# A change to a kernel

A Trainium2 kernel in Tile. Each change is traced through the code before it is run; then its result is given, and at the end why.

## The inputs

From the reference program:

~~~python
D_MODEL = 1024
BATCH = 1
SEQ = 1024
DEPTH = 1
D_MIX = 1024
HG_HEADS = 4
HG_KDIM = 128
HG_VDIM = 128
HG_WIDTH = HG_HEADS * HG_VDIM
HG_CHUNK = 64
SW_HEADS = 4
SW_HDIM = 64
SW_WIDTH = SW_HEADS * SW_HDIM
SW_PATTERNS = ((128, 1), (512, 4), (2048, 16))
SW_BLOCK = 128
RK_HEADS = 4
RK_HDIM = 64
RK_WIDTH = RK_HEADS * RK_HDIM
RK_DECAY_LORA = 64
RK_AAA_LORA = 64
RK_MV_LORA = 32
RK_GATE_LORA = 128
RK_GN_EPS = 64e-5
HG_IN = 4 * HG_WIDTH
SW_IN = 3 * SW_WIDTH
RK_IN = 3 * RK_WIDTH + RK_DECAY_LORA + RK_AAA_LORA + RK_GATE_LORA
N_IN = HG_IN + SW_IN + RK_IN
D_FF = 2816
CONV_W = 3
PLE_DIM = 256
NORM_EPS = 1e-6
kernel_name = 'hymba_style_hgrn2_dilated_rwkv7_hybrid'
~~~

The reference program's inputs, by name, type and shape:

~~~text
x: float32 [1, 1024, 1024]
p: float32 [1, 1, 1024, 256]
w_in: float32 [1, 1024, 3840]
w_out: float32 [1, 1024, 1024]
norm_mix_g: float32 [1, 1024]
norm_ffn_g: float32 [1, 1024]
norm_ple_g: float32 [1, 1024]
final_norm_g: float32 [1024]
hgrn_lower_bounds: float32 [1, 512]
hgrn_gnorm_g: float32 [1, 512]
rwkv_mu: float32 [1, 1024]
rwkv_w0: float32 [1, 256]
rwkv_w2: float32 [1, 64, 256]
rwkv_a0: float32 [1, 256]
rwkv_a2: float32 [1, 64, 256]
rwkv_g2: float32 [1, 128, 256]
rwkv_k_k: float32 [1, 256]
rwkv_k_a: float32 [1, 256]
rwkv_r_k: float32 [1, 4, 64]
rwkv_ln_w: float32 [1, 256]
rwkv_ln_b: float32 [1, 256]
rwkv_v0: float32 [0, 256]
rwkv_v1: float32 [0, 256, 32]
rwkv_v2: float32 [0, 32, 256]
ffn_up: float32 [1, 1024, 5632]
ffn_conv_w: float32 [1, 3, 5632]
ffn_conv_b: float32 [1, 5632]
ffn_down: float32 [1, 2816, 1024]
ple_proj: float32 [1, 256, 1024]
ple_gate: float32 [1, 1024, 1024]
~~~

## The kernel

This version passes the check below. Parts that the changes do not touch are left out, as marked.

~~~python
import math
from contextlib import ExitStack
from itertools import chain
import numpy as np
import concourse.bass as bass
import concourse.tile as tile
from concourse import mybir
F32 = mybir.dt.float32
F32R = mybir.dt.float32r
U8 = mybir.dt.uint8
AF = mybir.ActivationFunctionType
ALU = mybir.AluOpType
AX = mybir.AxisListType
PSUM = bass.MemoryType.PSUM
P = 128
T = 1024
HT = 512
ND = 8
# ... lines 19 to 37 left out
    same = (pp // 64) == (ff // 64)
# ... lines 39 to 55 left out
def interleave(order, streams):
    live = dict(streams)
    while live:
        for s in order:
            if s in live and next(live[s], STOP) is STOP:
                del live[s]
def handover(a, b, steps=14):
# ... lines 63 to 65 left out
    for i, _ in enumerate(b):
# ... lines 67 to 71 left out
class Trunk:
# ... lines 73 to 77 left out
    def nm(self, s):
        self.uid += 1
        return f"{s}_{self.uid}"
    def load_w(self, src):
        nc = self.nc
        raw = self.wpool.tile([P, 1024], F32, tag="wraw", name=self.nm("wraw"), bufs=2)
        nc.sync.dma_start(raw, src)
        return self.split_w(raw)
    WB = 6
    def split2(self, src, eng):
        nc = self.nc
        hi = self.wpool.tile([P, HT], F32R, tag="whi", name=self.nm("whi"), bufs=self.WB)
        self.cast = nc.scalar.copy(hi, src).ins
        lo = self.wpool.tile([P, HT], F32R, tag="wlo", name=self.nm("wlo"), bufs=self.WB)
        eng.tensor_tensor(lo, src, hi.bitcast(F32), ALU.subtract)
        return hi, lo
    def split_w(self, raw):
        parts = []
        for b in (0, 1):
            self.uid += 1
            parts.append(self.split2(raw[:, b * HT:(b + 1) * HT], self.nc.gpsimd if self.uid % 2 else self.nc.vector))
        def w(k):
            hi, lo = parts[k // 4]
            s = slice((k % 4) * P, (k % 4 + 1) * P)
            return hi[:, s], lo[:, s]
        return w
    def mm3(self, ps, w, x, first, last, halves=(0, 1)):
# ... lines 105 to 112 left out
    def dense(self, ps, w, X, ks, halves=(0, 1)):
        ks = list(range(ks)) if isinstance(ks, int) else ks
        for k in ks:
            self.mm3(ps, w(k), X[k], k == ks[0], k == ks[-1], halves)
    def xall(self):
        X = [({}, {}) for _ in range(ND)]
        for h in (1, 0):
            for k in range(ND):
                X[k][0][h] = self.xpool[h].tile([P, HT], F32R, tag=f"xh{k}", name=self.nm("xh"), bufs=1)
                X[k][1][h] = self.xpool[h].tile([P, HT], F32R, tag=f"xl{k}", name=self.nm("xl"), bufs=1)
        return X
    def split_x(self, dst, hf, src, alt=0):
        nc = self.nc
        hi, lo = dst
        nc.scalar.copy(hi[hf], src)
        eng = nc.gpsimd if alt else nc.vector
        eng.tensor_tensor(lo[hf], src, hi[hf].bitcast(F32), ALU.subtract)
    def rstd_bcast(self, acc, scale, eps, mxp):
        nc = self.nc
        ps, pb = mxp if isinstance(mxp, (tuple, list)) else (mxp.tile([P, n], F32, tag="mx", name=self.nm("ps_ss")) for n in (4, HT))
        return self.rstd_spread(self.rstd(ps, (acc,), scale, eps), pb)
    def rstd(self, ps, accs, scale=1.0 / 1024, eps=EPS, wait=False):
        steps = self.rstd_steps(ps, accs, scale, eps)
        return steps if wait else list(steps)[-1]
    def rstd_steps(self, ps, accs, scale, eps):
        nc = self.nc
        for i, acc in enumerate(accs):
# ... lines 140 to 145 left out
            if i == 0:
                r = self.spool.tile([P, n], F32, tag="rst", name=self.nm("rst"), bufs=2)
                nc.vector.tensor_scalar(r, pi, scale, eps, ALU.mult, ALU.add)
            else:
                nc.vector.scalar_tensor_tensor(r, pi, scale, r, ALU.mult, ALU.add)
# ... lines 151 to 153 left out
    def rstd_spread(self, r2, pb):
        nc = self.nc
        for tb in range(r2.shape[1]):
            nc.tensor.matmul(pb[:, tb * P:(tb + 1) * P], r2[:, tb:tb + 1].broadcast_to([P, P]), self.ident,
                             start=True, stop=True, is_transpose=True)
        return pb
    def spread2(self, pb, r, n):
        for tb in range(n):
            for h in (0, 1):
                self.nc.tensor.matmul(pb[64 * h:64 * h + 64, tb * P:(tb + 1) * P],
                                      r[:, 2 * tb + h:2 * tb + h + 1].broadcast_to([P, 64]), self.ident,
                                      start=True, stop=True)
    def sq_acc(self, acc, src, first):
        nc = self.nc
        if first:
            nc.scalar.activation(acc, src, AF.Square)
        else:
            t = self.spool.tile([P, HT], F32, tag="sqt", name=self.nm("sqt"), bufs=2)
            nc.scalar.activation(t, src, AF.Square)
            nc.vector.tensor_tensor(acc, acc, t, ALU.add)
    def norm_apply(self, pb, h, g0, hf, X, pool=None):
        nc = self.nc
        for k in range(ND):
            t = (pool or self.spool).tile([P, HT], F32, tag="sqt", name=self.nm("nrm"), bufs=4 if pool else 2)
            nc.vector.scalar_tensor_tensor(t, h(k), self.par[:, g0 + k:g0 + k + 1], pb, ALU.mult, ALU.mult)
            self.split_x(X[k], hf, t, alt=k % 2)
    def build(self):
        tc, nc = self.tc, self.nc
        with ExitStack() as st:
# ... lines 183 to 194 left out
            with tc.tile_pool(name="keep", bufs=1) as keep:
# ... lines 196 to 204 left out
            self.pxp = emb.enter_context(self.pool("px", side="right"))
# ... lines 206 to 219 left out
    def pool(self, name, **kw):
        return self.tc.tile_pool(name=name, reuse_waits="tile", **{"bufs": 1, **kw})
    def slot(self, s):
        return self.slots.tile([P, T], F32, tag="slot", name=self.nm(s), bufs=self.NSLOT)
    def setup(self):
# ... lines 225 to 228 left out
        self.ident = self.cst[:, CC_ID:CC_ID + P]
        self.bone = self.cst[:, CC_BONE:CC_BONE + P]
        self.msk = self.cst[:, CC_MSK:CC_MSK + P].rearrange("p (m i) -> p m i", i=64)
        self.id64 = self.cst[:, CC_I64:CC_I64 + 64]
# ... lines 233 to 254 left out
    def proj(self, j):
        ps = self.early.pop(j, None)
        if ps is None:
            w = self.load_w(self.a["w_in"][j])
            ps = self.dps.tile([P, T], F32, tag="dp", name=self.nm("dp"))
            self.dense({0: ps[:, :HT], 1: ps[:, HT:]}, w, self.X, ND)
        return ps
    def scale(self, ps, r):
        self.nc.vector.tensor_tensor(ps, ps, r, ALU.mult)
    def phase_mix(self):
        nc, tc = self.nc, self.tc
        self.mix_norm()
        with tc.tile_pool(name="slots", bufs=1) as slots:
            self.slots, self.NSLOT = slots, 8
# ... lines 269 to 272 left out
        with tc.tile_pool(name="hg", bufs=1) as slots, tc.tile_pool(name="sw", bufs=1) as sp:
            self.slots, self.NSLOT = slots, 11
# ... lines 275 to 285 left out
    def mix_norm(self):
        nc = self.nc
        X = self.xall()
        self.X = X
        self.R = self.keep.tile([P, T], F32, name="rstd")
        g = self.par[:, PC_MIX:PC_MIX + ND]
        halves = [slice(hf * HT, (hf + 1) * HT) for hf in (0, 1)]
        self.ps0 = ExitStack()
        ps0 = self.ps0.enter_context(self.pool("ps0", space=PSUM))
        with self.tc.tile_pool(name="st", bufs=1) as sp:
# ... lines 296 to 299 left out
            xT = self.a["xT"].rearrange("(a two) p t -> a p two t", two=2)
            raws = {}
            for hf, sl in enumerate(halves):
# ... lines 303 to 310 left out
            for hf, sl in enumerate(halves):
                acc = sp.tile([P, HT], F32, tag="sacc", name=self.nm("acc"), bufs=2)
                for k in range(ND):
                    x = xs[hf][k // 2][:, k % 2, :]
                    hi, lo = X[k][0][hf], X[k][1][hf]
                    nc.scalar.activation(hi, x, AF.Copy, scale=g[:, k:k + 1])
                    nc.vector.scalar_tensor_tensor(lo, x, g[:, k:k + 1], hi.bitcast(F32), ALU.mult, ALU.subtract)
                    for j in (0, 1):
                        self.mm3({hf: self.early[j][:, sl]}, w[j](k), X[k], k == 0, k == ND - 1, (hf,))
# ... lines 320 to 328 left out
                self.dense({hf: self.early[2][:, sl]}, w[2], X, ND, halves=(hf,))
    def project_rest(self, js):
        nc = self.nc
        w = None
        for i, j in enumerate(js):
# ... lines 334 to 336 left out
            for k in range(ND):
                self.mm3({0: ps[:, :HT], 1: ps[:, HT:]}, w(k), self.X[k], k == 0, k == ND - 1)
# ... lines 339 to 354 left out
    def finish(self, kind, dst, src, r):
        if kind == 2:
            self.nc.vector.tensor_tensor(dst, src, r, ALU.mult)
        else:
            self.scale(src, r)
            self.nc.scalar.activation(dst, src, AF.Sigmoid)
        if kind in (1, 3):
            self.nc.vector.tensor_tensor(dst, dst, src, ALU.mult)
    def project_late(self, js):
        nc = self.nc
        for j in js:
# ... lines 366 to 370 left out
            for hf in (0, 1):
                ps = self.mxp.tile([P, HT], F32, tag="mx", name=self.nm("zp"))
                self.dense({hf: ps}, w, self.X, ND, halves=(hf,))
                dst = slice((hf ^ turn) * HT, ((hf ^ turn) + 1) * HT)
# ... lines 375 to 387 left out
    def mix_in(self, j, ti, name, slot=None):
        nc = self.nc
        ps = self.proj(j)
        self.scale(ps, self.R)
        t = (slot or self.slot)(name)
        nc.scalar.activation(t, ps, AF.Copy, scale=self.omm[:, ti:ti + 1])
        nc.vector.scalar_tensor_tensor(t[:, 1:], ps[:, :T - 1], self.par[:, PC_MU + ti:PC_MU + ti + 1],
                                       t[:, 1:], ALU.mult, ALU.add)
        return t
    def rwkv(self):
        nc, tc = self.nc, self.tc
        lt = self.mix_in(0, 6, "lora")
        nc.scalar.activation(lt[0:64, :], lt[0:64, :], AF.Tanh)
        sg = self.mix_in(1, 7, "sg")
        nc.scalar.activation(sg, sg, AF.Sigmoid)
        self.z = {}
        js = iter((*range(8, 16), 24, 25, 26, 16, 17, 20, 21, 19, 23, 27, 28, 29, 18, 22))
        for p in (0, 1):
            d = {}
            with tc.tile_pool(name=f"pre{p}", bufs=1) as tp:
                self.rwkv_prep(p, tp, lt, d)
                self.rwkv_inverse(p, tp, d)
            lead, n = self.FILL[p]
            fill = self.project_rest([next(js) for _ in range(n)])
            for _ in range(8 * lead):
                next(fill)
            with tc.tile_pool(name=f"rk{p}", bufs=1) as rp:
                self.rwkv_main(p, rp, sg, d, fill)
            self.rwkv_norm(p, sg, d, 1, fill)
            for _ in fill:
                pass
        self.rest = list(js)
    FILL = (5, 10), (4, 8)
    def rwkv_prep(self, p, tp, lt, d):
        nc, par = self.nc, self.par
        def tr(name):
            return tp.tile([P, T], F32, tag="tr", name=self.nm(name), bufs=8)
        def col(c):
            return par[:, c + p:c + p + 1]
        k = self.mix_in(2 + 3 * p, 2 + p, "k", tr)
        if p == 0:
            self.load_masks(tp)
            self.ps0.close()
            self.mxp = self.psm.enter_context(self.pool("mx", bufs=4, space=PSUM))
        mxp = self.mxp
        sq = tr("kksq")
        nc.scalar.activation(sq, k, AF.Square, scale=col(PC_KK))
        pss = mxp.tile([P, 16], F32, tag="mx", name=self.nm("kks"))
        for tb in range(8):
            nc.tensor.matmul(pss[:, 2 * tb:2 * tb + 2], sq[:, tb * P:(tb + 1) * P], self.bone2, start=True, stop=True)
        r1 = self.spool.tile([P, 16], F32, tag="kr1", name=self.nm("kr1"), bufs=1)
        nc.vector.tensor_scalar(r1, pss, 1e-24, None, ALU.max)
        r2 = self.spool.tile([P, 16], F32, tag="kr2", name=self.nm("kr2"), bufs=1)
        nc.gpsimd.tensor_tensor(r2, r1, self.mhalf, ALU.pow)
        w, a = tr("w"), tr("a")
        for hf in (0, 1):
            sl = slice(hf * HT, (hf + 1) * HT)
            ps = mxp.tile([P, HT], F32, tag="mx", name=self.nm("lo"))
            nc.tensor.matmul(ps, par[0:64, PC_LORA + p * P:PC_LORA + (p + 1) * P], lt[0:64, sl], start=True, stop=True)
            nc.scalar.activation(w[:, sl], ps, AF.Sigmoid, bias=col(PC_W0))
            ps = mxp.tile([P, HT], F32, tag="mx", name=self.nm("lo"))
            nc.tensor.matmul(ps, par[64:128, PC_LORA + p * P:PC_LORA + (p + 1) * P], lt[64:128, sl], start=True, stop=True)
            nc.scalar.activation(a[:, sl], ps, AF.Sigmoid, bias=col(PC_A0))
        nc.scalar.activation(w, w, AF.Exp, scale=-EXP_M05)
        dz = tr("dz")
        w3 = w.rearrange("p (c i) -> p c i", i=64)
        dz3 = dz.rearrange("p (c i) -> p c i", i=64)
        nc.gpsimd.memset(dz, 0.0)
        nc.vector.tensor_copy(dz3[:, :, 0:1], w3[:, :, 0:1])
        nc.vector.memset(w3[:, :, 0:1], 0.0)
        gam = tr("gam")
        nc.vector.tensor_tensor_scan(gam, w, dz, 0.0, ALU.mult, ALU.add)
        ig = tr("ig")
        for hf in (0, 1):
            nc.vector.reciprocal(ig[:, hf * HT:(hf + 1) * HT], gam[:, hf * HT:(hf + 1) * HT])
        ai = tr("ai")
        nc.vector.tensor_tensor(ai, a, ig, ALU.mult)
        r = self.mix_in(3 + 3 * p, 0 + p, "r", tr)
        kkn = tr("kkn")
        for hf in (0, 1):
            sl = slice(hf * HT, (hf + 1) * HT)
# ... lines 469 to 489 stand in the diff
        bv = self.slot("bv")
        prod = tr("prod")
        nc.vector.scalar_tensor_tensor(prod, r, col(PC_RK), k, ALU.mult, ALU.mult)
        for hf in (0, 1):
            sl = slice(hf * HT, (hf + 1) * HT)
            pb = mxp.tile([P, HT], F32, tag="mx", name=self.nm("bon"))
            nc.tensor.matmul(pb, self.bone, prod[:, sl], start=True, stop=True)
# ... lines 497 to 502 stand in the diff
        sc = self.slot("sc")
        sc3 = sc.rearrange("p (c i) -> p c i", i=64)
# ... lines 505 to 513 stand in the diff
        nc = self.nc
        zs = self.zpool.tile([P, T], F32, tag=f"scz{p}", name=f"scz{p}")
        nc.sync.dma_start(zs, d["sc"].rearrange("p c i -> p (c i)"))
        At = tp.tile([64, 32, 32], F32, tag="tr", name=self.nm("At"), bufs=8)
        z4 = zs.rearrange("(h b j) (u c i) -> h b c u j i", h=2, b=2, c=2, i=32)
        for h in (0, 1):
            for b in (0, 1):
                o = (2 * h + b) * 16
                (nc.sync, nc.scalar)[b].dma_start(At[o:o + 16], z4[h, b, b])
        Tb = tp.tile([64, 32, 32], F32, tag="tr", name=self.nm("Tb"), bufs=8)
        nc.gpsimd.memset(Tb, 0.0)
        nc.gpsimd.memset(Tb.rearrange("p a b -> p (a b)")[:, 0:1024:33], 1.0)
        tmp = tp.tile([64, 1024], F32, tag="tr", name=self.nm("Tt"), bufs=8)
        for j in range(31):
            n, m = 31 - j, j + 1
            t3 = tmp[:, :n * m].rearrange("p (a b) -> p a b", b=m)
            nc.vector.tensor_tensor(t3, At[:, j, j + 1:].unsqueeze(2).broadcast_to([64, n, m]),
                                    Tb[:, j, 0:m].unsqueeze(1).broadcast_to([64, n, m]), ALU.mult)
            nc.vector.tensor_tensor(Tb[:, j + 1:, 0:m], Tb[:, j + 1:, 0:m], t3, ALU.add)
        Ub = tp.tile([64, 32, 32], F32, tag="tr", name=self.nm("Ub"), bufs=8)
        nc.vector.tensor_copy(Ub, Tb.rearrange("p i c -> p c i"))
        for nm, t, q in (("T", Tb, nc.sync), ("U", Ub, nc.scalar)):
            z = self.zpool.tile([64, T], F32, tag=f"{nm}z{p}", name=f"{nm}z{p}")
            q.dma_start(z, t.rearrange("p i c -> p (i c)"))
            z4 = z.rearrange("(o u) (i c) -> o i u c", o=4, c=32)
            if nm == "T":
                d["T"] = c = self.slots.tile([P, 16, 32], F32, tag="rk_T", name=self.nm("Tc"), bufs=1)
                for o in range(4):
                    q.dma_start(c[32 * o:32 * o + 32], z4[o])
            else:
                d["U"] = c = self.slots.tile([P, 16, 2, 32], F32, tag="rk_U", name=self.nm("Uc"), bufs=1)
                nc.gpsimd.memset(c, 0.0)
                for o in range(4):
                    q.dma_start(c[32 * o:32 * o + 32, :, o % 2, :], z4[o])
    def rwkv_main(self, p, rp, sg, d, fill):
        y = self.slot("y")
        d.update(y=y, y3=y.rearrange("p (c v) -> p c v", v=64), S=None)
        live = [self.rwkv_join(rp, d)]
        for slot in range(22):
            if slot % 4 == 0 and slot < 16:
                live.append(self.rwkv_group(slot // 4, rp, d))
            if slot == 15:
                live.append(self.rwkv_norm_steps(p, sg, d, 0))
            live = [s for s in live if next(s, STOP) is not STOP]
            next(fill, None)
    def rwkv_join(self, rp, d):
        nc, T1, U = self.nc, d["T"], d["U"]
        py = self.mxp.tile([P, 16, 32], F32, tag="mx", name=self.nm("py"))
        for c in range(16):
            for lo, hi in self.HALVES:
                nc.tensor.matmul(py[hi, c, :], d["sc"][lo, c, 32:64], T1[lo, c, :], start=True, stop=True)
        Y = rp.tile([P, 16, 32], F32, name=self.nm("Y"))
        for _, hi in self.HALVES:
            nc.scalar.copy(Y[hi], py[hi])
        yield
        pu = self.mxp.tile([P, 16, 32], F32, tag="mx", name=self.nm("pu"))
        for c in range(16):
            for lo, hi in self.HALVES:
                nc.tensor.matmul(pu[lo, c, :], Y[hi, c, :], U[hi, c, 1, :], start=True, stop=True)
        for lo, _ in self.HALVES:
            nc.scalar.copy(U[lo, :, 1, :], pu[lo])
        d["U64"] = U.rearrange("p c b i -> p c (b i)")
        yield
    HALVES = tuple((slice(a, a + 32), slice(a + 32, a + 64)) for a in (0, 64))
    def rwkv_norm(self, p, sg, d, hf, fill):
        for _ in self.rwkv_norm_steps(p, sg, d, hf):
            for _ in range(6):
                next(fill, None)
    def rwkv_norm_steps(self, p, sg, d, hf):
        nc, mxp, par = self.nc, self.mxp, self.par
        y, y3 = d["y"], d["y3"]
        def col(c):
            return par[:, c + p:c + p + 1]
        sl, cs = slice(hf * HT, (hf + 1) * HT), slice(8 * hf, 8 * hf + 8)
        y, y3 = y[:, sl], y3[:, cs, :]
        if hf == 0:
            d["o"] = self.keep.tile([P, T], F32, tag="oc", name=self.nm("oc"), bufs=2)
        o = d["o"][:, sl]
        mean = self.spool.tile([P, 8], F32, tag="kr1", name=self.nm("gnm"), bufs=1)
        nc.vector.tensor_reduce(mean, y3, AX.X, ALU.add)
        nc.vector.tensor_scalar(mean, mean, 1.0 / 64, None, ALU.mult)
        nc.vector.tensor_tensor(y3, y3, mean.unsqueeze(2).broadcast_to([P, 8, 64]), ALU.subtract)
        nc.scalar.activation(o, y, AF.Square)
        var = self.spool.tile([P, 8], F32, tag="kr2", name=self.nm("gnv"), bufs=1)
        nc.vector.tensor_reduce(var, o.rearrange("p (c v) -> p c v", v=64), AX.X, ALU.add)
        nc.vector.tensor_scalar(var, var, 1.0 / 64, GN_EPS, ALU.mult, ALU.add)
        rs = self.spool.tile([P, 8], F32, tag="kr3", name=self.nm("gnr"), bufs=1)
        nc.gpsimd.tensor_tensor(rs, var, self.mhalf[:, :8], ALU.pow)
        nc.vector.tensor_tensor(y3, y3, rs.unsqueeze(2).broadcast_to([P, 8, 64]), ALU.mult)
        yield
        yield
        pt = mxp.tile([P, HT], F32, tag="mx", name=self.nm("yt"))
        for c in range(8):
            for q in self.QUADS:
                nc.tensor.matmul(pt[q, c * 64:(c + 1) * 64], y3[q, c, :], self.id64[q], start=True, stop=True)
        nc.vector.tensor_scalar(o, pt, col(PC_LNW), col(PC_LNB), ALU.mult, ALU.add)
        nc.vector.tensor_tensor(o, o, d["bv"][:, sl], ALU.add)
        pg = mxp.tile([P, HT], F32, tag="mx", name=self.nm("pg"))
        nc.tensor.matmul(pg, par[:, PC_G2 + p * P:PC_G2 + (p + 1) * P], sg[:, sl], start=True, stop=True)
        nc.vector.tensor_tensor(o, o, pg, ALU.mult)
        if hf:
            self.o[6 + p] = d["o"]
            self.dump(f"o{6 + p}", d["o"])
        yield
    def dump(self, name, t):
        if name in self.dbg:
            self.nc.sync.dma_start(self.dbg[name], t)
    def rwkv_group(self, g, rp, d):
        nc, mxp = self.nc, self.mxp
        cs = slice(4 * g, 4 * g + 4)
        ar, gC = d["ar"], d["gC"]
        def c3(t):
            return t.rearrange("p (c i) -> p c i", i=64)[:, cs, :]
        def rt(name, shape, bufs=2):
            return rp.tile(shape, F32, tag=name, name=self.nm(name), bufs=bufs)
        def mx(name, *shape):
# ... lines 630 to 688 stand in the diff
                else:
# ... lines 690 to 705 stand in the diff
        nc, par = self.nc, self.par
        sp = self.spool
        lb = par[:, PC_LB:PC_LB + 4]
        e = sp.tile([P, 4], F32, tag="lbe", name="lbe", bufs=1)
        nc.vector.tensor_tensor(e, lb, lb, ALU.subtract)
        nc.scalar.activation(e, e, AF.Exp)
        s = sp.tile([P, 4], F32, tag="lbs", name="lbs", bufs=1)
        nc.vector.reciprocal(s, e)
        nc.vector.tensor_tensor(s, s, e, ALU.mult)
        self.lb = self.cpool.tile([P, 4], F32, name="lb")
        nc.vector.tensor_tensor(self.lb, s, s, ALU.subtract)
        self.olb = self.cpool.tile([P, 4], F32, name="olb")
        nc.vector.tensor_scalar(self.olb, self.lb, -1.0, 1.0, ALU.mult, ALU.add)
    def hgrn_head(self, h):
        nc, mxp, par, spool = self.nc, self.mxp, self.par, self.spool
        j0 = 8 + 4 * h
        def view(t, off, *dims):
            return bass.AP(t.tensor, t.offset + off, [t.ap[0], *dims])
        f = self.zload(j0, self.slot)
        q = self.zload(j0 + 1, self.slot)
        yield
        nc.vector.tensor_scalar(f, f, self.olb[:, h:h + 1], self.lb[:, h:h + 1], ALU.mult, ALU.add)
        k = self.slot("hk")
        for a, b in ((0, HT), (HT, 0)):
            nc.vector.tensor_scalar(k[:, a:a + HT], f[:, b:b + HT], -1.0, 1.0, ALU.mult, ALU.add)
        qt = self.slot("qt")
        nc.vector.tensor_tensor(qt, q, f, ALU.mult)
        yield
        S = self.slot("hS")
        nc.gpsimd.memset(S[:, HT:], 0.0)
        S3 = [S[:, a:a + HT].rearrange("p (c i) -> p c i", i=P) for a in (0, HT)]
        def mask(l):
            return self.hgmask(l).unsqueeze(1).broadcast_to([P, 4, P])
        Tt = self.slot("hT")
        off = 0
        Tc = f
        for i in (0, 1):
            sc = mxp.tile([P, 4, P], F32, tag="mx", name=self.nm("hsc"))
            for c in range(4):
                nc.tensor.matmul(sc[:, c, :], k[:, (1 - i) * HT + c * P:(1 - i) * HT + (c + 1) * P],
                                 q[:, i * HT + c * P:i * HT + (c + 1) * P], start=True, stop=True)
            nc.vector.copy_predicated(S3[i], mask(0), sc)
        def blocks(l):
            n = 1 << (l - 1)
            return n, HT // n, ([HT + n, 2], [2 * n, 256 // n], [1, n])
        def keys(l):
            n, nb, half = blocks(l)
            ks = spool.tile([P, HT], F32, tag="sqt", name=self.nm("ks"), bufs=2)
            nc.scalar.copy(view(ks, 0, [n, 2], [2 * n, nb // 2], [1, n]), view(k, 0, *half))
            return ks
        ks = keys(1)
        yield
        for l in range(1, 8):
            n, nb, half = blocks(l)
            qq = view(qt, 0, *half)
            sc = mxp.tile([P, 4, P], F32, tag="mx", name=self.nm("hsc"))
            for c in range(4):
                nc.tensor.matmul(sc[:, c, :], ks[:, c * P:(c + 1) * P],
                                 view(qt, c * P, [2 * n, 64 // n], [HT + n, 2], [1, n]), start=True, stop=True)
            nc.vector.copy_predicated(S3[0], mask(l), sc)
            (nc.gpsimd if l % 2 else nc.vector).tensor_tensor(
                view(k, 0, *half), view(k, 0, *half), view(Tc, nb + 1, [-nb - 1, 2], [2, nb // 2], [0, n]), ALU.mult)
            nc.vector.tensor_tensor(qq, qq, view(Tc, 1, [nb - 1, 2], [2, nb // 2], [0, n]), ALU.mult)
            if l < 7:
                ks = keys(l + 1)
            Tn = Tt[:, off:off + nb]
            T3 = Tc.rearrange("p (b two) -> p b two", two=2)
            nc.vector.tensor_tensor(Tn, T3[:, :, 0], T3[:, :, 1], ALU.mult)
            Tc = Tn
            off += nb
            if l == 7:
                vc = self.zload(j0 + 2, self.slot)
            yield
        nc.vector.copy_predicated(S3[1], mask(8), S3[0])
        nc.vector.copy_predicated(S3[0], mask(8), self.zero.unsqueeze(1).broadcast_to([P, 4, P]))
        V = self.slot("hV")
        for hf in (0, 1):
            pt = mxp.tile([P, HT], F32, tag="mx", name=self.nm("vt"))
            for c in range(4):
                nc.tensor.transpose(pt[:, c * P:(c + 1) * P], vc[:, hf * HT + c * P:hf * HT + (c + 1) * P], self.ident)
            nc.scalar.copy(V[:, hf * HT:(hf + 1) * HT], pt)
        kt = self.slot("hkt")
        for hf in (0, 1):
            pt = mxp.tile([P, HT], F32, tag="mx", name=self.nm("vt"))
            for c in range(4):
                nc.tensor.transpose(pt[:, c * P:(c + 1) * P], k[:, hf * HT + c * P:hf * HT + (c + 1) * P], self.ident)
            nc.scalar.copy(kt[:, hf * HT:(hf + 1) * HT], pt)
        yield
        st = self.slot("hst")
        def at(cc, swap=False):
            c = (4 + cc if cc < 4 else 7 - cc) ^ (4 if swap else 0)
            return slice(c * P, (c + 1) * P)
        for hf in (0, 1):
            pk = mxp.tile([P, 4, P], F32, tag="mx", name=self.nm("hkv"))
            for c in range(4):
# ... lines 801 to 803 left out
                nc.tensor.matmul(pk[:, c, :], kt[:, at(cc, True)], V[:, at(cc)], start=True, stop=True)
            for c in range(4):
# ... lines 806 to 809 left out
                if cc == 0:
                    nc.vector.tensor_copy(dst, pk[:, c, :])
                else:
                    nc.vector.scalar_tensor_tensor(dst, st[:, cc * P:(cc + 1) * P],
                                                   Tc[:, at(cc).start // P:at(cc).start // P + 1], pk[:, c, :],
# ... lines 815 to 817 left out
        for hf in (0, 1):
            po = mxp.tile([P, 4, P], F32, tag="mx", name=self.nm("hpo"))
            for c in range(4):
                cc = 7 - c if hf == 0 else c
                s = at(cc)
                nc.tensor.matmul(po[:, c, :], S[:, s], V[:, s], start=True, stop=cc == 0)
# ... lines 824 to 831 left out
        nc.vector.tensor_reduce(ss, sq.rearrange("p (c v) -> p c v", v=P), AX.X, ALU.add)
# ... lines 833 to 838 left out
        for hf in (0, 1):
            sl = slice((1 - hf) * HT, (2 - hf) * HT)
            pt = mxp.tile([P, HT], F32, tag="mx", name=self.nm("vt"))
            for c in range(4):
                nc.tensor.transpose(pt[:, c * P:(c + 1) * P], o3[:, hf * 4 + c, :], self.ident)
            nc.vector.scalar_tensor_tensor(oa[:, sl], pt if hf else pt[:, ::-1], par[:, PC_GN + h:PC_GN + h + 1], oa[:, sl], ALU.mult, ALU.mult)
# ... lines 845 to 847 left out
    def swa(self, sp):
        pend, fin, load = [], None, self.swa_load(sp, 0)
        yield
        for p in (0, 1):
            d = load
            self.swa_values_in(d)
            for qb in range(10):
# ... lines 855 to 863 left out
                if qb < 8:
                    pend.append((qb, *cur))
# ... lines 866 to 869 left out
    def swa_load(self, sp, p):
        d = {"p": p}
        for i, n in enumerate("qkv"):
# ... lines 873 to 875 left out
    def swa_values_in(self, d):
        nc, vc = self.nc, d["v"]
        V = self.sp.tile([P, T], F32, tag="sslot", name=self.nm("sV"), bufs=4)
        for hf in (0, 1):
            pt = self.mxp.tile([P, HT], F32, tag="mx", name=self.nm("vt"))
            for c in range(4):
                nc.tensor.transpose(pt[:, c * P:(c + 1) * P], vc[:, hf * HT + c * P:hf * HT + (c + 1) * P], self.ident)
            nc.scalar.copy(V[:, hf * HT:(hf + 1) * HT], pt)
        d["V"] = V.rearrange("p (b c) -> p b c", c=P)
    HEADS = slice(0, 64), slice(64, 128)
    def swa_scores(self, sp, d, qb):
# ... lines 887 to 892 left out
        for b in range(0, nk, HT):
            w = min(HT, nk - b)
            for h, hs in enumerate(self.HEADS):
                nc.tensor.matmul(pq[h][:, b:b + w], d["q"][hs, qb * P:nk], d["k"][hs, b:b + w], start=True, stop=True)
        lgs = []
        for h in (0, 1):
# ... lines 899 to 903 left out
            nc.scalar.activation(lg[:, :nk], lg[:, :nk], AF.Exp, bias=nm, scale=-1.0,
                                 accum_out=den[:, 2 * qi + h:2 * qi + h + 1])
            lgs.append(lg)
        return den, lgs
    def swa_turn(self, sp, qb, den, lgs):
        nc, nk, pT = self.nc, (qb + 1) * P, []
        for lg in lgs:
            t = sp.tile([P, T], F32, tag="pT", name=self.nm("pT"), bufs=2)
            pT.append(t)
            for b in range(0, nk, HT):
                w = min(HT, nk - b)
                pt = self.mxp.tile([P, HT], F32, tag="mx", name=self.nm("swt"))
                for kb in range(w // P):
                    nc.tensor.transpose(pt[:, kb * P:(kb + 1) * P], lg[:, b + kb * P:b + (kb + 1) * P], self.ident)
                (nc.vector.tensor_copy if b else nc.scalar.copy)(t[:, b:b + w], pt[:, :w])
        return qb, den, pT
    def swa_values(self, sp, d, qb, den, pT):
# ... lines 921 to 925 left out
        for kb in range(qb + 1):
            for h, hs in enumerate(self.HEADS):
# ... lines 928 to 932 left out
    def swa_out(self, d, qb, o, den):
# ... lines 934 to 936 left out
        os = slice((qb - 3) * P, (qb + 1) * P)
# ... lines 938 to 942 left out
    def o_split(self, k):
        if self.O is None:
            self.done.append(k)
# ... lines 946 to 948 left out
    def phase_out(self, hp, x0, emb):
# ... lines 950 to 957 left out
        def rows(m, halves):
# ... lines 959 to 962 left out
            if len(turns) > 1:
                ws.append(self.load_w(self.a["w_out"][turns[1][0]]))
# ... lines 965 to 977 left out
        for i, n in enumerate(("p1", "p2")):
# ... lines 979 to 981 left out
        px, pw = [], []
        parts = [(px, self.pxp, "pT", 0), (pw, pwp, "ple_proj", 0), (px, self.pxp, "pT", 1), (pw, pwp, "ple_proj", 1)]
# ... lines 984 to 994 left out
        for m in range(5):
            self.embed(m, pw, px, self.dps.tile([P, T], F32, tag="dp", name=self.nm("dp")))
        self.pe_in = (pw, px)
        return pb
    def embed(self, m, pw, px, ps):
        s = slice(m * P, (m + 1) * P)
        for k in (0, 1):
            (wh, wl), (xh, xl) = pw[k], px[k]
# ... lines 1003 to 1009 left out
    def pe_load(self, raws, dst, pool, src, k):
        raw = raws.tile([P, T], F32, tag="praw", name=self.nm("praw"), bufs=2)
        self.nc.sync.dma_start(raw, self.a[src][k])
        hi, lo = (pool.tile([P, T], F32R, name=self.nm(n)) for n in ("peh", "pel"))
        for c in (slice(0, HT), slice(HT, T)):
            self.nc.scalar.copy(hi[:, c], raw[:, c])
            self.nc.vector.tensor_tensor(lo[:, c], raw[:, c], hi[:, c].bitcast(F32), ALU.subtract)
        dst.append((hi, lo))
    def mul(self, *jobs):
        nc = self.nc
        for k in range(4):
            s = slice(k * P, (k + 1) * P)
            for part in range(3):
                for ps, w, X, start in jobs:
                    nc.tensor.matmul(ps, w[part == 2][:, s], X[k][part == 1], start=start and k == part == 0,
# ... lines 1025 to 1034 left out
    def op_split(self, n, k, src):
        hi, lo = self.TX[n][k]
        self.nc.scalar.copy(hi, src)
        self.nc.vector.tensor_tensor(lo, src, hi.bitcast(F32), ALU.subtract)
# ... lines 1039 to 1047 left out
    def ffn_first(self):
        self.units = [{"f": f} for f in range(NFF)]
        for d in self.units[:2]:
            d["raw"], d["rav"] = self.load_up(d["f"]), self.load_up(NFF + d["f"])
        for d in self.units[:2]:
            d["w1"] = self.split2(d["raw"][:, :HT], self.nc.vector)
    def ffn_operands(self, hs, up, emb):
# ... lines 1055 to 1057 left out
        first = self.units[:2]
# ... lines 1059 to 1097 left out
    def phase_up(self):
# ... lines 1099 to 1120 left out
        def unit(d, prev):
# ... lines 1122 to 1137 left out
            if prev:
                jobs.append((prev["G"][:, HT:], ws["3"], TX["p3"], False))
            if new:
                d["G"] = self.banks("g")
                jobs.append((d["G"][:, :HT], ws["1"], TX["p1"], True))
# ... lines 1143 to 1152 left out
            if prev:
                jobs.append((prev["V"][:, :HT], ws["4"], TX["p4"], False))
# ... lines 1155 to 1162 left out
            if new:
                jobs.append((d["G"][:, :HT], ws["2"], TX["p2"], False))
# ... lines 1165 to 1169 left out
        def conv(d, part):
# ... lines 1171 to 1176 left out
            nc.scalar.activation(t, u, AF.Identity, bias=par[:, PC_CB + j:PC_CB + j + 1], scale=cw[2])
# ... lines 1178 to 1203 left out
        for d in self.units:
# ... lines 1205 to 1214 left out
    def phase_down(self, ple):
# ... lines 1216 to 1225 left out
        S = {k: self.tile16(6 + k, F32) for k in (0, 1)}
# ... lines 1227 to 1229 left out
        for k in range(2, NK):
            S[k] = xl.tile([P, HT], F32, name=f"sr{k}")
        hp.append(ple.enter_context(self.pool("h3")))
# ... lines 1233 to 1239 left out
        def op_p1(k):
            nc.sync.dma_start(S[k], block(k, 1, 1))
            return S[k]
        def op_p7(k):
            nc.sync.dma_start(W1[k], block(k, 2, 1))
            V.tensor_tensor(S[k], S[k], W1[k], ALU.add)
            return S[k]
        def op_p6(k):
            nc.sync.dma_start(W2[k], block(k, 2, 2))
            V.tensor_tensor(S[k], S[k], W2[k], ALU.add)
            return S[k]
# ... lines 1251 to 1255 left out
        def op_p2(k):
            t = wst.tile([P, HT], F32, tag="ws", name=self.nm("ws"), bufs=4)
            nc.sync.dma_start(t, block(k, 1, 2))
            V.tensor_tensor(S[k], S[k], t, ALU.add)
            return t
        def op_p3(k):
            return S[k]
# ... lines 1263 to 1305 left out
        self.X = [({}, {}) for _ in range(ND)]
        xp = {0: ple.enter_context(self.pool("x0", side="right")), 1: ple.enter_context(self.pool("x1"))}
        for hf in (0, 1):
            for k in range(ND):
                for i in (0, 1):
                    self.X[k][i][hf] = xp[hf].tile([P, HT], F32R, name=self.nm("xh"))
# ... lines 1312 to 1314 left out
    def ple_norm(self, hf):
        acc = self.wst.tile([P, HT], F32, tag="ws", name=self.nm("acc"), bufs=4)
        for i, m in enumerate((4, 5, 6, 7, 0, 1, 2, 3)):
# ... lines 1318 to 1322 left out
        self.norm_apply(self.rstd_spread(r, b[:, HT:]), lambda k: self.h[k][hf], PC_PLE, hf, self.X)
    def phase_ple(self, ple):
# ... lines 1325 to 1338 left out
        def quarter(c, accs):
            q = slice(c * Q, (c + 1) * Q)
# ... lines 1341 to 1361 left out
        def gate(m, hf, ps, t, pe, q=slice(0, HT)):
# ... lines 1363 to 1367 left out
        for hf in (0, 1):
            sl = slice(hf * HT, (hf + 1) * HT)
            acc = pp.tile([P, HT], F32, tag="acc", name=self.nm("acc")) if hf == 0 else \
                self.wst.tile([P, HT], F32, tag="ws", name=self.nm("acc"), bufs=4)
            for m in range(ND):
# ... lines 1373 to 1380 left out
                self.dense({hf: ps}, w, self.X, ND, halves=(hf,))
                gate(m, hf, ps, t, pe)
                self.sq_acc(acc, self.h[m][hf], m == 0)
                if hf and m < shared:
                    hm = self.h[m][hf]
                    nc.scalar.activation(hm, hm, AF.Copy, scale=self.par[:, PC_FIN + m:PC_FIN + m + 1])
# ... lines 1387 to 1391 left out
        def part(c, ks):
            q = slice(c * Q, (c + 1) * Q)
            for k in ks:
                self.mm3({1: pair[:, c * HT:c * HT + Q]}, w(k), [{1: x[1][:, q]} for x in self.X[k]], k == 0, k == ND - 1, (1,))
        def rest(c):
            q = slice(c * Q, (c + 1) * Q)
# ... lines 1398 to 1468 left out
~~~

## The check

Each version is built for the chip and then run in the instruction-level simulator with its race detector on. The run must end, and the outputs must be finite and agree with the reference within bounds. A version can fail by a data race, a semaphore race, a deadlock, NaN or inf, wrong values, a read of memory that it has not written, or a refusal by the build. The simulator fills memory that was never written with NaN and refuses most reads of bytes that still belong to an earlier tile. Tile gives a tile its slot at its first write; tiles of one tag take their slots in the order in which the code first writes them, while other ready work may be reordered; a deadlock over slots is found when the kernel is built.

## Change 1, to the kernel above

~~~diff
--- before.py
+++ after.py
@@ -469,21 +469,21 @@
             pb = mxp.tile([P, HT], F32, tag="mx", name=self.nm("kkb"))
             self.spread2(pb, r2[:, 8 * hf:8 * hf + 8], 4)
             nc.vector.scalar_tensor_tensor(kkn[:, sl], k[:, sl], col(PC_KK), pb, ALU.mult, ALU.mult)
-        ar = self.slots.tile([P, 16, 2, 64], F32, tag="rk_ar", name=self.nm("ar"), bufs=1)
+        ar = self.slots.tile([P, 2, 16, 64], F32, tag="rk_ar", name=self.nm("ar"), bufs=1)
         def c3(t):
             return t.rearrange("p (c i) -> p c i", i=64)
         g3, kk3 = c3(gam), c3(kkn)
         be, kh = self.slot("bhat"), self.slot("khat")
         nc.vector.tensor_tensor(be, ai, kkn, ALU.mult)
-        nc.vector.scalar_tensor_tensor(ar[:, :, 0, 1:], kk3[:, :, 1:], -1.0, g3[:, :, :63], ALU.mult, ALU.mult)
-        nc.scalar.activation(ar[:, :, 0, 0:1], kk3[:, :, 0:1], AF.Copy, scale=-1.0)
+        nc.vector.scalar_tensor_tensor(ar[:, 0, :, 1:], kk3[:, :, 1:], -1.0, g3[:, :, :63], ALU.mult, ALU.mult)
+        nc.scalar.activation(ar[:, 0, :, 0:1], kk3[:, :, 0:1], AF.Copy, scale=-1.0)
         d.update(ar=ar, be=be, kh=kh)
         self.rwkv_scores(p, tp, d)
         v = d["v"] = self.mix_in(4 + 3 * p, 4 + p, "v")
         t = tr("ka")
         nc.vector.tensor_scalar(t, a, -1.0, col(PC_KA), ALU.add, ALU.mult)
         nc.vector.scalar_tensor_tensor(k, t, 1.0, k, ALU.add, ALU.mult)
-        nc.vector.tensor_tensor(ar[:, :, 1, :], c3(r), g3, ALU.mult)
+        nc.vector.tensor_tensor(ar[:, 1, :, :], c3(r), g3, ALU.mult)
         nc.gpsimd.tensor_tensor(kh, k, ig, ALU.mult)
         gC = self.spool.tile([P, 16], F32, tag="gC", name=self.nm("gC"), bufs=1)
         nc.vector.tensor_copy(gC.unsqueeze(2), g3[:, :, 63:64])
@@ -497,6 +497,7 @@
             nc.vector.tensor_tensor(bv[:, sl], v[:, sl], pb, ALU.mult)
         d.update(bv=bv, gC=gC)
     QUADS = slice(0, 64), slice(64, 128)
+    UNITS = [(u, slice(c, c + 64)) for u in range(4) for c in (0, 64)]
     def rwkv_scores(self, p, tp, d):
         nc, mxp = self.nc, self.mxp
         be3 = d["be"].rearrange("p (c i) -> p c i", i=64)
@@ -505,9 +506,8 @@
         for g in range(4):
             cs = slice(4 * g, 4 * g + 4)
             ps = mxp.tile([P, 4, 64], F32, tag="mx", name=self.nm("sc"))
-            for u in range(4):
-                for q in self.QUADS:
-                    nc.tensor.matmul(ps[q, u, :], be3[q, 4 * g + u, :], d["ar"][q, 4 * g + u, 0, :], start=True, stop=True)
+            for u, q in self.UNITS:
+                nc.tensor.matmul(ps[q, u, :], be3[q, 4 * g + u, :], d["ar"][q, 0, 4 * g + u, :], start=True, stop=True)
             nc.vector.tensor_tensor(sc3[:, cs, :], ps, self.msk[:, 0, :].unsqueeze(1).broadcast_to([P, 4, 64]), ALU.mult)
         d["sc"] = sc3
     def rwkv_inverse(self, p, tp, d):
@@ -630,59 +630,58 @@
             return mxp.tile([P, *shape], F32, tag="mx", name=self.nm(name))
         def wide(t, *dims):
             return t.unsqueeze(1).broadcast_to([P, 4, *dims])
-        units = [(u, q) for u in range(4) for q in self.QUADS]
-        a, r = ar[:, cs, 0, :], ar[:, cs, 1, :]
+        a, r = ar[:, 0, cs, :], ar[:, 1, cs, :]
         be, kh, v = c3(d["be"]), c3(d["kh"]), c3(d["v"])
         W, KV = rt("W", [P, 2, 4, 128]), rt("KV", [P, 2, 4, 64])
         for srcs, dst in (((a, be), W[:, :, :, 0:64]), ((kh, v), KV)):
             pt = mx("pt", 2, 4, 64)
             for i, src in enumerate(srcs):
-                for u, q in units:
+                for u, q in self.UNITS:
                     nc.tensor.matmul(pt[q, i, u, :], src[q, u, :], self.id64[q], start=True, stop=True)
             nc.scalar.copy(dst, pt)
         yield
         AR = rt("AR", [P, 4, 2, 64])
         ps = mx("sk", 4, 2, 64)
-        for u, q in units:
-            nc.tensor.matmul(ps[q, u, :, :], kh[q, u, :], ar[q, 4 * g + u, :, :], start=True, stop=True)
+        for u, q in self.UNITS:
+            nc.tensor.matmul(ps[q, u, :, :], kh[q, u, :], ar[q, :, 4 * g + u, :], start=True, stop=True)
         nc.vector.tensor_tensor(AR, ps, wide(self.msk, 2, 64), ALU.mult)
         ps = mx("sr", 4, 64)
-        for u, q in units:
+        for u, q in self.UNITS:
             nc.tensor.matmul(ps[q, u, :], be[q, u, :], r[q, u, :], start=True, stop=True)
         nc.vector.tensor_tensor(W[:, 1, :, 64:128], ps, wide(self.msk[:, 1, :], 64), ALU.mult)
         yield
         pk = mx("pk", 4, 64)
-        for u, q in units:
+        for u, q in self.UNITS:
             nc.tensor.matmul(pk[q, u, :], AR[q, u, 0, :], KV[q, 1, u, :], start=True, stop=True)
         nc.scalar.copy(W[:, 0, :, 64:128], pk)
         yield
         X = rt("X", [P, 4, 128])
         px = mx("px", 4, 128)
-        for u, q in units:
+        for u, q in self.UNITS:
             nc.tensor.matmul(px[q, u, :], d["U64"][q, 4 * g + u, :], W[q, 0, u, :], start=True, stop=True)
         nc.scalar.copy(X, px)
         yield
         MG = rt("MG", [P, 4, 128])
         pg = mx("pgm", 4, 128)
-        for u, q in units:
+        for u, q in self.UNITS:
             nc.tensor.matmul(pg[q, u, :], X[q, u, 0:64], W[q, 1, u, :], start=True, stop=True)
         nc.vector.tensor_tensor(MG[:, :, 0:64], pg[:, :, 0:64], wide(self.id64, 64), ALU.add)
         nc.vector.tensor_tensor(MG[:, :, 64:128], pg[:, :, 64:128], r, ALU.add)
         N = rt("N", [P, 4, 64])
         pn = mx("pn", 4, 64)
-        for u in range(4):
-            for q in self.QUADS:
+        for i in range(0, 8, 2):
+            for u, q in self.UNITS[i:i + 2]:
                 nc.tensor.matmul(pn[q, u, :], W[q, 1, u, 0:64], X[q, u, 64:128], start=True, stop=False)
-            for q in self.QUADS:
+            for u, q in self.UNITS[i:i + 2]:
                 nc.tensor.matmul(pn[q, u, :], KV[q, 0, u, :], KV[q, 1, u, :], start=False, stop=True)
         nc.vector.tensor_tensor(N, pn, gC[:, cs].unsqueeze(2).broadcast_to([P, 4, 64]), ALU.mult)
         yield
         before = []
         for u in range(4):
-            c = 4 * g + u
+            t = 4 * g + u
             S = d["S"]
             before.append(S)
-            if c < 15:
+            if t < 15:
                 d["S"] = rt("S", [P, 64], bufs=7)
                 if S is None:
                     nc.vector.tensor_copy(d["S"], N[:, u, :])
@@ -690,16 +689,18 @@
                     pS = mx("pS", 64)
                     for q in self.QUADS:
                         nc.tensor.matmul(pS[q], MG[q, u, 0:64], S[q], start=True, stop=True)
-                    nc.vector.scalar_tensor_tensor(d["S"], pS, gC[:, c:c + 1], N[:, u, :], ALU.mult, ALU.add)
+                    nc.vector.scalar_tensor_tensor(d["S"], pS, gC[:, t:t + 1], N[:, u, :], ALU.mult, ALU.add)
             yield
         py = mx("pyo", 4, 64)
-        for u, S in enumerate(before):
-            terms = [(W[:, 1, u, 64:128], X[:, u, 64:128]), (AR[:, u, 1, :], KV[:, 1, u, :])]
-            if S is not None:
-                terms.append((MG[:, u, 64:128], S))
-            for i, (w, x) in enumerate(terms):
-                for q in self.QUADS:
-                    nc.tensor.matmul(py[q, u, :], w[q], x[q], start=i == 0, stop=i == len(terms) - 1)
+        for i in range(0, 8, 2):
+            two = self.UNITS[i:i + 2]
+            for u, q in two:
+                nc.tensor.matmul(py[q, u, :], W[q, 1, u, 64:128], X[q, u, 64:128], start=True, stop=False)
+            for u, q in two:
+                nc.tensor.matmul(py[q, u, :], AR[q, u, 1, :], KV[q, 1, u, :], start=False, stop=before[u] is None)
+            for u, q in two:
+                if before[u] is not None:
+                    nc.tensor.matmul(py[q, u, :], MG[q, u, 64:128], before[u][q], start=False, stop=True)
         nc.scalar.copy(d["y3"][:, cs, :], py)
         yield
     def hgrn_setup(self):
~~~

### Trace

1. The diff, hunk by hunk.
- Hunk 1: `ar` (SBUF, tag `rk_ar`, bufs=1) goes from [P, 16, 2, 64] to [P, 2, 16, 64]; its three writers are re-indexed.
- Hunk 2: new class attribute `UNITS = [(u, slice(c, c + 64)) for u in range(4) for c in (0, 64)]`.
- Hunk 3: `rwkv_scores` loops over `UNITS` into PSUM tile `sc` (tag `mx`) and reads `ar[q, 0, 4g+u, :]`.
- Hunk 4: `rwkv_group` uses `self.UNITS`; views `a`, `r` are re-indexed; `sk` reads `ar[q, :, 4g+u, :]`; the `pn` loop runs over pairs; `c` becomes `t`.
- Hunk 5: `gC[:, t:t + 1]`; the `pyo` accumulation is rewritten over pairs.

2. Does `UNITS` evaluate in the class body, and to what? A comprehension there cannot see class names beyond its first iterable. This one uses only `range(4)`, the literal `(0, 64)` and the builtin `slice`; it does not name `QUADS`. It gives (0, 0:64), (0, 64:128), (1, 0:64), (1, 64:128), up to (3, 64:128). The removed `units` had u outer and `QUADS` inner: the same eight entries in the same order. `UNITS[i:i + 2]` for i = 0, 2, 4, 6 is both partition halves of u = 0, 1, 2, 3.

3. Size and writers of `ar`. 2·16·64·4 = 8192 bytes per partition, before and after. Element (s, c, i) now sits at s·1024 + c·64 + i.
- `ar[:, 0, :, 1:]` has shape [P, 16, 63], steps 64 and 1, matching `kk3[:, :, 1:]` and `g3[:, :, :63]`.
- `ar[:, 0, :, 0:1]` is [P, 16, 1], matching `kk3[:, :, 0:1]`. The two writes cover elements 0..1023 exactly once.
- `ar[:, 1, :, :]` is [P, 16, 64], elements 1024..2047, written from `c3(r)` and `g3`.
Every byte has a writer under the name `ar`.

4. Is anything read before it is written? `rwkv_scores` is called after the plane-0 writes and before the plane-1 write. Its read `d["ar"][q, 0, 4 * g + u, :]`: g=0, u=0 gives elements 0..63; g=2, u=1 gives chunk 9, 576..639; g=3, u=3 gives 960..1023. All lie in plane 0. Plane 1 is read only in `rwkv_group`, which `rwkv_main` starts after `rwkv_prep` returns. For p=1 the new `ar` takes the single `rk_ar` slot at its first write, after the p=0 readers, which were all traced earlier. Those readers need nothing from p=1, so no slot cycle forms.

5. Views in `rwkv_group`. With `cs = slice(4g, 4g+4)`, `a = ar[:, 0, cs, :]` and `r = ar[:, 1, cs, :]` are [P, 4, 64]. For g=3, `a` is 768..1023 and `r` is 1792..2047, inside the 2048 row. `src[q, u, :]` as stationary operand is [64, 64] with unit step; `r[q, u, :]` as moving operand likewise. The add `MG[:, :, 64:128] = pg[...] + r` has one PSUM input and one SBUF input of shape [P, 4, 64]. All consistent.

6. The `sk` matmul, whose moving operand changes form. Before, `ar[q, c, :, :]` was 128 contiguous elements. Now `ar[q, :, c, :]` is [64 partitions, 2, 64] with steps 1024 and 1.
- Order: the stream gives s=0 then s=1, 64 each, and the output `ps[q, u, :, :]` is [64, 2, 64] in that order. The mask `wide(self.msk, 2, 64)` meets the same planes as before.
- Range: c=0 reads 0..63 and 1024..1087; c=9 reads 576..639 and 1600..1663; c=15 reads 960..1023 and 1984..2047.
- Could the later step be taken as a partition move or run off the row? The Trainium skill, "SBUF — State Buffer", says later dims step along the same partition, warns of steps of a whole row, and gives 32768 elements as too large for the step field. The row here is 2048 elements and the step 1024, so both runs stay inside the row and within the field.
- Form: the same page describes an operand as a start address with step and count pairs in a 4-D layout, so two free dims fit. The 128 output columns are 512 bytes; u=3 ends at byte 2048, the end of one bank.

7. The `pn` loop. i=0: start matmuls for (0, 0:64) and (0, 64:128), then the two accumulating ones; i=6: the same for u=3. Can a `start=True` clear the bits of an open group? The Trainium skill, "PSUM — Partial Sum Buffer", says the clear covers the bank on the quadrants written, that matmuls complete in program order, and that groups in different quadrants are independent. Partitions 0:64 are quadrants 0–1 and 64:128 are quadrants 2–3, so the second start leaves the first group alone. The group of u is closed before the start of u+1 clears bits, and a clear keeps data. Values hold.

8. The `pyo` loop against the old one.
- g=0, u=0: `before[0]` is None, since `rwkv_main` sets `S=None`. Emitted: term 1 start on both halves, term 2 with `stop=True` on both, no third. The old code had two terms, with stop at index 1: equal.
- g=0, u=1: `before[1]` is the S copied from `N[:, 0, :]`. Term 2 has `stop=False`; term 3 `MG[q, 1, 64:128]` with `before[1][q]` stops. Equal to the old three terms.
- g=3, u=3: t=15 skips the update, `before[3]` is the S made at t=14, three terms again.
`W[q, 1, u, 64:128]` selects the same elements as the old `W[:, 1, u, 64:128][q]`; likewise X, AR, KV and MG. `before` has four entries when the loop runs. Term-major order within each u keeps the bit rule of step 7.

9. Row tiles in one bank. The two halves use rows 0 and 64 of the array and write one PSUM tile. The PSUM page reports the collision for different row tiles on one bank and quadrant; these outputs lie in disjoint quadrants. The diff emits each such pair with identical PSUM addresses and order, adding or removing no matmul, so each keeps its TensorE neighbours.

10. The rename. `t = 4 * g + u` sits in `rwkv_group`; the other `t` names there are parameters of `c3` and `wide`, in their own scope. Does a stale `c` remain? The one line between hunks 4 and 5 is `else:`, and the context lines on either side of it, `nc.vector.tensor_copy(d["S"], N[:, u, :])` and `pS = mx("pS", 64)`, do not use `c`; the one later use became `gC[:, t:t + 1]`. t runs 1..14 there, inside [P, 16]. No `units` name survives: each loop in the hunk was converted. Other users of `ar` are `rwkv_scores` and `rwkv_group` only; `rwkv_inverse`, `rwkv_join` and the norm take `sc`, `T`, `U`, `y`, `bv`.

11. Waits and slots. No `yield`, tile allocation or instruction was removed, so `mx` (4 slots) and `S` (7 slots) rotate as before, and Tile derives the waits from the new access ranges.

12. Weighing. Steps 2 to 11 found no fault: all writers and readers of `ar` moved together and the matmul streams are unchanged. The riskiest new access is the strided moving operand `ar[q, :, 4 * g + u, :]`. It is closed by `ar[:, 1, :, :]`, written in `rwkv_prep` before any group starts, and by the step of 1024 inside a 2048 row. The forecast is a pass.

Verdict before the run: it passes the check (chance of passing: 91 in 100).

### Result

The version passed the check. It also gave the right result on a Trainium2 chip.

## Why change 1 passed

A near version failed with a data race:

~~~text
PsumBankConflict: PSUM bank conflict (core 0): PE WRITE(sc_113_595) and the earlier PE WRITE(sc_113_595) both use PSUM bank 5, partitions 64-95, and nothing orders them: the earlier instruction is PE instruction #298 and engine PE is only synchronized with PE instructions through #282. PSUM collision: two Tensor Engine matmuls from different row tiles (stationary operands at SBUF partitions 64 and 0, tiling mode 64x64) write the same PSUM bank quadrant (partitions 64-127 and 64-127) without ordering. The PE array runs different row tiles of one tiling mode concurrently; on trn2 this is NRT error 1004 (PSUM_COLLISION) at 4 or more fp32 columns per matmul and silently wrong sums at 1-2 columns [cut]
~~~

From that version to this one (the hunks that bear on the fault; 4 others are left out):

~~~diff
--- before.py
+++ after.py
@@ -498,7 +498,5 @@
         d.update(bv=bv, gC=gC)
     QUADS = slice(0, 64), slice(64, 128)
-    CROSS = [(2 * b + c, 2 * b + h, slice(64 * h, 64 * h + 64), slice(64 * c, 64 * c + 64))
-             for b in (0, 1) for h, c in ((0, 0), (1, 1), (0, 1), (1, 0))]
-    SAME = [(e, slice(c, c + 64)) for e in range(4) for c in (0, 64)]
+    UNITS = [(u, slice(c, c + 64)) for u in range(4) for c in (0, 64)]
     def rwkv_scores(self, p, tp, d):
         nc, mxp = self.nc, self.mxp
@@ -509,6 +507,6 @@
             cs = slice(4 * g, 4 * g + 4)
             ps = mxp.tile([P, 4, 64], F32, tag="mx", name=self.nm("sc"))
-            for u, e, h, c in self.CROSS:
-                nc.tensor.matmul(ps[c, e, :], be3[h, 4 * g + u, :], d["ar"][h, 0, 4 * g + u, :], start=True, stop=True)
+            for u, q in self.UNITS:
+                nc.tensor.matmul(ps[q, u, :], be3[q, 4 * g + u, :], d["ar"][q, 0, 4 * g + u, :], start=True, stop=True)
             nc.vector.tensor_tensor(sc3[:, cs, :], ps, self.msk[:, 0, :].unsqueeze(1).broadcast_to([P, 4, 64]), ALU.mult)
         d["sc"] = sc3
~~~

The easiest place to break is the pairing of operand partitions with output partitions among matmuls that share a PSUM bank. `ps[q, u, :]`, `be3[q, 4 * g + u, :]` and `d["ar"][q, 0, 4 * g + u, :]` take one `q` from `UNITS`. Row tile 0 therefore writes only partitions 0-63 and row tile 64 only 64-127 of `sc`, 4·64·4 = 1024 bytes in one bank.

The near version split `q` into `h` for operands and `c` for output. In `CROSS`, `(1, 1)` reads at partition 64 and writes 64-127; the next entry, `(0, 1)`, reads at 0 and also writes 64-127. These are likely the pair in the message: `sc_113_595`, bank 5, stationary operands at 64 and 0, with 64 columns each.

The rule comes from the message: different row tiles of one tiling mode run concurrently and may not write one bank quadrant without ordering. The Trainium skill, "PSUM — Partial Sum Buffer", reports the same measurement. It also quotes a stricter vendor sentence that bars different row tiles from accessing one bank at the same time, whatever the quadrant, which the message does not apply. This version shares the bank across disjoint quadrants and was right on the chip. The near version on a chip: not run.

The new layout of `ar` holds because its three writers and all its readers moved together.

The trace in hindsight. Step 9 decided it, with step 2 giving the entries of `UNITS`: each row tile keeps its own quadrants. Step 12 ranked the strided `ar[q, :, 4 * g + u, :]` as riskiest; the near version has the same plane-first `ar`, as its `d["ar"][h, 0, 4 * g + u, :]` shows, and the failure reported for it is on quadrants instead. The build and the chip run settle step 6: the step of 1024 inside a 2048 row is accepted and reads the right elements. Step 9 did not weigh the vendor's stricter per-bank sentence; the chip run answers that for this kernel alone. Step 10's list of the users of `ar` covered printed lines and assumed none in those left out.

To carry over. When a change rewrites the index list that drives 64-partition matmuls into one PSUM tile, list for each entry the start partition of the operands and the output partitions. Check that no output quadrant of the bank is written from two different row tiles without ordering.
